# A change to a kernel

A Trainium2 kernel in raw Bass. Each change is traced through the code before it is run; then its result is given, and at the end why.

## The inputs

From the reference program:

~~~python
D_MODEL = 1024
BATCH = 1
SEQ = 1024
DEPTH = 2
DEC_BATCH = 8
DEC_SEQ = 8
PAST_LEN = 256
PAGE_SIZE = 128
N_A = DEPTH // 2
N_B = DEPTH - N_A
CONV_WIDTH = 3
WINDOWS = (128, 512, 2048)
DILATIONS = (1, 4, 16)
N_ATTN_GROUPS = 3
HEADS_PER_GROUP = 8
HEAD_DIM = D_MODEL // HEADS_PER_GROUP
N_KV_HEADS = HEADS_PER_GROUP
KV_WIDTH = N_KV_HEADS * HEAD_DIM
Q_WIDTH = N_ATTN_GROUPS * HEADS_PER_GROUP * HEAD_DIM
WINDOW_MAX = max(WINDOWS)
ROPE_THETA = 10000.0
MOE_GROUPS = 4
EXPERTS_PER_GROUP = 4
N_EXPERTS = MOE_GROUPS * EXPERTS_PER_GROUP
EXPERT_TOP_K = 2
D_EXPERT = D_MODEL // 2
EXPERT_BLOCK = 128
RMS_EPS = 1e-6
NEG_BIG = -1e30
kernel_name = 'yoco_shortconv_dilated_swa_hmoe_step'
_drawn_inputs = setup_inputs
def setup_inputs(seed: int = 0) -> dict:
    key = jax.random.key(seed)
    ks = jax.random.split(key, 24)
    def nrm(k, shape, scale):
        return jax.random.normal(k, shape, jnp.float32) * scale
    w_buf = min(WINDOW_MAX, PAST_LEN)
    return {
        'x_prompt': nrm(ks[0], (BATCH, SEQ, D_MODEL), 1.0),
        'x_sample': nrm(ks[1], (DEC_BATCH, DEC_SEQ, D_MODEL), 1.0),
        'cache_k': nrm(ks[2], (DEC_BATCH, w_buf, N_KV_HEADS, HEAD_DIM), 1.0),
        'cache_v': nrm(ks[3], (DEC_BATCH, w_buf, N_KV_HEADS, HEAD_DIM), 1.0),
        'state_conv': nrm(ks[4], (N_A, DEC_BATCH, CONV_WIDTH - 1, D_MODEL), 1.0),
        'norm_mix': 1.0 + nrm(ks[5], (DEPTH, D_MODEL), 0.02),
        'norm_ffn': 1.0 + nrm(ks[6], (DEPTH, D_MODEL), 0.02),
        'norm_kv': 1.0 + nrm(ks[7], (D_MODEL,), 0.02),
        'norm_final': 1.0 + nrm(ks[8], (D_MODEL,), 0.02),
        'conv_w_in': nrm(ks[9], (N_A, D_MODEL, 3 * D_MODEL), D_MODEL ** -0.5),
        'conv_kernel': nrm(ks[10], (N_A, CONV_WIDTH, D_MODEL), CONV_WIDTH ** -0.5),
        'conv_w_out': nrm(ks[11], (N_A, D_MODEL, D_MODEL), D_MODEL ** -0.5),
        'attn_w_q': nrm(ks[12], (N_B, D_MODEL, Q_WIDTH), D_MODEL ** -0.5),
        'attn_w_kv': nrm(ks[13], (D_MODEL, 2 * KV_WIDTH), D_MODEL ** -0.5),
        'attn_w_o': nrm(ks[14], (N_B, KV_WIDTH, D_MODEL), KV_WIDTH ** -0.5),
        'router_group_w': nrm(ks[15], (DEPTH, D_MODEL, MOE_GROUPS), D_MODEL ** -0.5),
        'router_group_b': nrm(ks[16], (DEPTH, MOE_GROUPS), 0.01),
        'router_expert_w': nrm(ks[17], (DEPTH, D_MODEL, N_EXPERTS), D_MODEL ** -0.5),
        'router_expert_b': nrm(ks[18], (DEPTH, N_EXPERTS), 0.01),
        'expert_w1': nrm(ks[19], (DEPTH, N_EXPERTS, D_MODEL, D_EXPERT), D_MODEL ** -0.5),
        'expert_w3': nrm(ks[20], (DEPTH, N_EXPERTS, D_MODEL, D_EXPERT), D_MODEL ** -0.5),
        'expert_w2': nrm(ks[21], (DEPTH, N_EXPERTS, D_EXPERT, D_MODEL), D_EXPERT ** -0.5),
    }
def setup_inputs(seed=0):
    import zlib
    import numpy as np
    out = dict(_drawn_inputs(seed))
    spreads = {}
    factors = {'norm_kv': 2.85, 'norm_final': 2.98, 'router_group_b': 3.779, 'router_expert_b': 3.31}
    for name, (base, spread) in spreads.items():
        noise = np.random.default_rng([zlib.crc32(name.encode()), seed]).standard_normal(out[name].shape)
        drawn = base * np.exp(spread * noise) if base else spread * noise
        out[name] = jnp.asarray(drawn.astype(out[name].dtype))
    for name, factor in factors.items():
        out[name] = (out[name] * factor).astype(out[name].dtype)
    return out
~~~

## The kernel

This version passes the check below. Parts that the changes do not touch are left out, as marked.

~~~python
import math
from contextlib import ExitStack
import numpy as np
import concourse.bass as bass
from concourse import mybir
F32 = mybir.dt.float32
F32R = mybir.dt.float32r
I32 = mybir.dt.int32
ALU = mybir.AluOpType
ACT = mybir.ActivationFunctionType
AX = mybir.AxisListType
D = 1024
SEQ = 1024
DEC_B, DEC_S = 8, 8
NSMP = DEC_B * DEC_S
NTOK = SEQ + NSMP
P = 128
TILES = (NTOK + P - 1) // P
NPAD = TILES * P
DK = D // P
PAST = 256
WINDOW_KEYS = 128
GROUPS = 3
HEADS = 8
HD = 128
NE = 16
# ... lines 27 to 32 left out
MBLK = (2 * NTOK + NE * (P - 1)) // P
# ... lines 34 to 37 left out
ROUTE = EG + NE
ONE = 1
def begin(eng, *sems):
    for s in sems:
        for one in s if isinstance(s, list) else [s]:
            eng.sem_inc(one, ONE)
# ... lines 44 to 53 left out
    def sb(self, name, shape, dt=F32):
        return self.stack.enter_context(self.nc.sbuf_tensor(self.tag + name, shape, dt))
# ... lines 56 to 59 left out
def stage_load(nc, G, A, W):
    S = G.sem
    W.x_ready = [S(f"ld_x{u}") for u in range(TILES // 3)]
    W.w_ready, c_ready, zeroed = S("ld_w"), S("ld_const"), S("ld_zeroed")
# ... lines 64 to 84 left out
def stage_norm(nc, G, tag, xh, xl, keep=None, W=None, early=None):
    S = G.sem
    squares, var_ok, root_ok, rstd_ok, rows_ok, tr_ok, high_ok, low_ok, kept, w_scaled, w_high = (
# ... lines 88 to 91 left out
    rows = c.sb("rows", [P, 3, D])
    SETS = TILES // 3
    junk = c.ps("junk", [P, 2, 512])
    tp = [c.ps(f"tp{u}", [P, DK, P]) for u in range(3)]
    parts = [slice(i * 3, i * 3 + 3) for i in range(SETS)] if W is not None else [slice(0, TILES)]
    with nc.Block() as block:
        if keep is not None:
            @block.sync
            def _(sp):
                to, source, sem = early
# ... lines 102 to 116 left out
        def _(act):
# ... lines 118 to 128 left out
            else:
                for i in range(SETS):
                    act.wait_ge(W.x_ready[i], (16 if i < SETS - 1 else 32) + ONE)
                    for t in range(i * 3, i * 3 + 3):
                        if t >= 1:
                            act.wait_ge(squares, t + ONE)
                        act.activation(junk[:, :, :].rearrange("p a n -> p (a n)"), G.h[:, t, :], ACT.Square,
                                       accum_out=G.ssq[:, t:t + 1]).then_inc(squares, 1)
# ... lines 137 to 145 left out
        def _(dve):
# ... lines 147 to 154 left out
            def low_part(t):
                dve.wait_ge(high_ok, t + 1 + ONE)
                dve.tensor_tensor(xl[:, :, t * P:(t + 1) * P], tp[t % 3][:, :, :], xh[:, :, t * P:(t + 1) * P].bitcast(F32),
                                  ALU.subtract).then_inc(low_ok, 1)
# ... lines 159 to 171 left out
        def _(pe):
            begin(pe, tr_ok)
            def transposes(t, u):
                pe.wait_ge(rows_ok, t + 1 + ONE)
                for k in range(DK):
                    mm = pe.transpose(tp[u][:, k, :], rows[:, u, k * P:(k + 1) * P], G.ident[:, :])
                mm.then_inc(tr_ok, 1)
# ... lines 179 to 185 left out
def stage_conv(nc, G, A, xh, xl, W, zT, w_out):
    S = G.sem
    w_ready = [S(f"cv_w_ready{u}") for u in range(2)]
    cb_ok, u_ok = ([S(f"cv_{n}{v}") for v in range(2)] for n in ("copied", "gated"))
    small_ready, scaled, high_ok, low_ok, prod_ok, chain, last_ok, stored, zero_ok, z_ok = (S("cv_" + n) for n in (
# ... lines 191 to 198 left out
    wh, wl = W.wh, W.wl
# ... lines 200 to 208 left out
    with nc.Block() as block:
# ... lines 210 to 236 left out
        def _(pool):
# ... lines 238 to 240 left out
            pool.memset(zT[:, :, NTOK:], 0.0).then_inc(zero_ok, 1)
            g = G.gcol[:, GAIN_MIX0, :].unsqueeze(2).to_broadcast([P, DK, 3 * P])
            def prepare(f, u, turn):
# ... lines 244 to 248 left out
                pool.tensor_tensor(wl[:, u], raw[u], wh[:, u].bitcast(F32), ALU.subtract).then_inc(low_ok, 1)
# ... lines 250 to 255 left out
        def _(pe):
            begin(pe, prod_ok)
            with pe.Fori(0, DK // 2) as i:
                for u in range(2):
                    pe.wait_ge(low_ok, i * 2 + u + ONE)
                    for n, (c0, cn) in enumerate(CHUNKS):
# ... lines 262 to 264 left out
                        for part in range(3):
                            for k in range(DK):
                                for q, (w, x) in enumerate(((wh, xh), (wh, xl), (wl, xh))):
                                    mm = pe.matmul(pp[part][m % 2][:, 0:cn], w[:, u, k, part, :], x[:, k, c0:c0 + cn],
                                                   start=(k == 0 and q == 0), stop=(k == DK - 1 and q == 2))
                        mm.then_inc(prod_ok, 1)
        @block.scalar
        def _(act):
            begin(act, cb_ok, high_ok)
            def high_part(f, u):
                act.wait_ge(scaled, f + ONE)
                act.activation(wh[:, u], raw[u], ACT.Copy).then_inc(high_ok, 1)
            def copies(i, u, n, c0, cn):
# ... lines 278 to 282 left out
                act.activation(csb[:, m % 2, 0:cn], pp[0][m % 2][:, 0:cn], ACT.Copy).then_inc(cb_ok[m % 2], 1)
# ... lines 284 to 295 left out
        def _(dve):
# ... lines 297 to 300 left out
            with dve.Fori(0, DK // 2) as i:
                for u in range(2):
# ... lines 303 to 306 left out
                    for n, (c0, cn) in enumerate(CHUNKS):
# ... lines 308 to 312 left out
                        if n == NC - 1:
                            up = dve.tensor_tensor(hist_view(u)[:, :, CONV - 1:],
                                                   q[:, w:cn].rearrange("p (b s) -> p b s", s=DEC_S),
                                                   cs[:, w:cn].rearrange("p (b s) -> p b s", s=DEC_S), ALU.mult)
                        up.then_inc(u_ok[m % 2], 1)
                    dve.wait_ge(u_ok[m % 2], i * NC + m // 2 + 1 + ONE)
                    dve.tensor_copy(last[:, bass.ds(f, 1), 0:CONV - 1], ub[:, u, SEQ:UW])
                    dve.tensor_copy(last[:, bass.ds(f, 1), CONV - 1:].rearrange("p a (b s) -> p (a b) s", s=CONV - 1),
                                    hist_view(u)[:, :, DEC_S:]).then_inc(last_ok, 1)
                    for j in range(CONV):
                        k = kc[:, bass.ds(f, 1), j]
                        for src, dst in (
                            (ub[:, u, j:j + SEQ], acc[:, 0:SEQ]),
                            (hist_view(u)[:, :, j:j + DEC_S], acc[:, SEQ:].rearrange("p (b s) -> p b s", s=DEC_S)),
                        ):
                            if j == 0:
                                op = dve.tensor_scalar(dst, src, k, None, ALU.mult)
                            else:
                                op = dve.scalar_tensor_tensor(out=dst, in0=src, scalar=k, in1=dst,
                                                              op0=ALU.mult, op1=ALU.add)
                            link(op)
                    assert link.n == LINKS
                    z = zT[:, bass.ds(f, 1), 0:NTOK].rearrange("p a n -> p (a n)")
                    dve.tensor_tensor(z, acc[:, :], z, ALU.mult).then_inc(z_ok, 1)
    c.close()
# ... lines 338 to 345 stand in the diff
    wl = c.sb("wl", [P, DK, D], F32R)
# ... lines 347 to 352 stand in the diff
        def _(sp):
            begin(sp, rest, x_ready)
            sp.dma_start(w.raw[:, w.early:, :], w.dram[:, w.early:, :]).then_inc(rest, 16)
            for who in range(2):
                sp.wait_ge(wl_ok[who], DK // 2 + ONE)
            sp.dma_start(G.h[:, 0:QT, :], A["x_prompt"].rearrange("b (t p) d -> p (b t) d", p=P)).then_inc(x_ready, 16)
            sp.dma_start(G.h[0:NSMP, QT, :], A["x_sample"].rearrange("b s d -> (b s) d")).then_inc(x_ready, 16)
        @block.gpsimd
        def _(pool):
            begin(pool, wl_ok[1], zeroed)
            for k in range(1, DK, 2):
                pool.wait_ge(wh_ok, k + 1 + ONE)
                pool.tensor_tensor(wl[:, k, :], w.raw[:, k, :], wh[:, k, :].bitcast(F32), ALU.subtract).then_inc(wl_ok[1], 1)
                pool.wait_ge(wl_ok[1], k // 2 + 1 + ONE)
            pool.memset(G.h[NSMP:P, QT, :], 0.0).then_inc(zeroed, 1)
# ... lines 368 to 439 stand in the diff
def halves(m, half):
    n = (DK, DK, DE // P)[m] // 2
    return slice(half * n, (half + 1) * n)
def stage_route(nc, G, A, tag, layer, R):
    S = G.sem
    scaled, gain_ready = S(f"{tag}_scaled"), S(f"{tag}_gain_ready")
    (var_ok, root_ok, rstd_ok, rows_ok, tr_ok, xt_ok, small_ready, logit_ok, bias_ok, chain, exp_in, exp_ok, both_ok,
     count_ok, hot_ok, tok_ok) = (S(f"{tag}_{n}") for n in (
         "var", "root", "rstd", "rows", "transposed", "xt", "small_ready", "logits", "biased", "chain", "exp_in",
         "exp", "both", "counted", "one_hot", "slot_tok"))
    stored = [S(f"{tag}_stored{u}") for u in range(3)]
    piece = S(f"{tag}_w_low_half")
    c = Ctx(nc, tag + "_")
    st = c.sb("stats", [P, 3, TILES])
    rows = c.sb("rows", [P, 3, D])
    xt = c.sb("xt", [P, 3, DK, P])
    wr = c.sb("wr", [P, DK, ROUTE])
    bias = c.sb("bias", [P, ROUTE])
    gain = c.sb("gain", [P, D])
    lg = c.sb("logits", [P, TILES, ROUTE])
    tp = [c.ps(f"tp{u}", [P, DK, P]) for u in range(3)]
    pl = [c.ps(f"pl{u}", [P, 512]) for u in range(2)]
    T = TILES
    e4 = c.sb("e4", [P, 6, T, EG])
# ... lines 464 to 471 left out
    ex = c.sb("ex", [P, 4, NE])
# ... lines 473 to 489 left out
    with nc.Block() as block:
        @block.sync
        def _(sp):
# ... lines 493 to 499 left out
            with sp.Fori(0, T // 3) as i:
                for u in range(3):
                    sp.wait_ge(rows_ok, i * 3 + u + 1 + ONE)
                    sp.dma_start(A["s_rows"][bass.ds((i * 3 + u) * P, P), :], rows[:, u, :]).then_inc(stored[u], 16)
# ... lines 504 to 511 left out
        def _(act):
# ... lines 513 to 515 left out
            def copy_out(t, u):
                act.wait_ge(tr_ok, t + 1 + ONE)
                act.activation(xt[:, u], tp[u][:, :, :], ACT.Copy).then_inc(xt_ok, 1)
# ... lines 519 to 524 left out
            def high(m):
                act.wait_ge(R.raw_ready[m], 16 + ONE)
                for half in range(2):
                    k = halves(m, half)
                    act.activation(R.wh[m][:, k, :], R.raw[m][:, k, :], ACT.Copy).then_inc(R.hi_ok[m], 1)
            high(0)
            act.wait_ge(exp_in, 1 + ONE)
            act.activation(exp_t[:, 1], exp_t[:, 0], ACT.Exp).then_inc(exp_ok, 1)
            act.wait_ge(exp_in, 2 + ONE)
            act.activation(e2, ge, ACT.Exp).then_inc(exp_ok, 1)
            high(1)
        @block.gpsimd
        def _(pool):
            begin(pool, R.lo_ok, piece)
            for m in range(2):
                for half in range(2):
                    k = halves(m, half)
                    pool.wait_ge(R.hi_ok[m], half + 1 + ONE)
# ... lines 543 to 551 left out
        def _(pe):
            begin(pe, tr_ok, logit_ok, count_ok, tok_ok)
            pe.wait_ge(small_ready, 16 * 5 + ONE)
            def transposes(t, u):
                pe.wait_ge(rows_ok, t + 1 + ONE)
                for k in range(DK):
                    mm = pe.transpose(tp[u][:, k, :], rows[:, u, k * P:(k + 1) * P], G.ident[:, :])
                mm.then_inc(tr_ok, 1)
            def logits(t, u):
                pe.wait_ge(xt_ok, t + 1 + ONE)
                pe.wait_ge(bias_ok, t + ONE)
                for k in range(DK):
                    mm = pe.matmul(pl[0][:, 0:ROUTE], xt[:, u, k, :], wr[:, k, :], start=(k == 0), stop=(k == DK - 1))
                mm.then_inc(logit_ok, 1)
# ... lines 566 to 579 left out
            for t in range(T):
                rows_in = P if t < T - 1 else NTOK - P * (T - 1)
                for k in range(2):
                    pe.wait_ge(hot_ok, n + 1 + ONE)
                    mm = pe.matmul(pl[1][:, 256:256 + MBLK], hr[0:rows_in, n % 2, :], hb[0:rows_in, n % 2, :],
                                   start=(n == 0), stop=(n == 2 * T - 1))
                    mm.then_inc(tok_ok, 1)
                    n += 1
        @block.vector
        def _(dve):
            dve.memset(ones[:, :], 1.0)
            begin(dve, var_ok, rstd_ok, rows_ok, scaled, bias_ok, exp_in, both_ok, hot_ok, chain)
            dve.tensor_scalar(st[:, 0, :], G.ssq[:, :], 1.0 / D, EPS, ALU.mult, ALU.add).then_inc(var_ok, 1)
# ... lines 593 to 595 left out
            def scale_rows(t, u):
                dve.tensor_scalar(rows[:, u, :], G.h[:, bass.ds(t, 1), :].rearrange("p a d -> p (a d)"),
                                  st[:, 2, bass.ds(t, 1)], None, ALU.mult).then_inc(scaled, 1)
                dve.wait_ge(scaled, t + 1 + ONE)
                dve.tensor_tensor(rows[:, u, :], rows[:, u, :], gain[:, :], ALU.mult).then_inc(rows_ok, 1)
            def add_bias(t):
                dve.wait_ge(logit_ok, t + 1 + ONE)
                dve.tensor_tensor(lg[:, bass.ds(t, 1), :].rearrange("p a n -> p (a n)"), pl[0][:, 0:ROUTE],
                                  bias[:, :], ALU.add).then_inc(bias_ok, 1)
# ... lines 605 to 689 left out
def stage_experts(nc, G, A, tag, layer, R):
    S = G.sem
# ... lines 692 to 700 left out
    HK = DE // P
    raw, raw_ready = R.raw, R.raw_ready
    wh = R.wh + [c.sb("wh_w2", [P, HK, D], F32R)]
    wl = R.wl + [c.sb("wl_w2", [P, HK, D], F32R)]
# ... lines 705 to 714 left out
    tp = c.ps("tp", [P, DK, P])
# ... lines 716 to 718 left out
    py = c.ps("py", [P, 2, 512])
# ... lines 720 to 915 left out
def stage_combine_out(nc, G, A, tag, R):
    S = G.sem
    got = [S(f"{tag}_gathered{u}") for u in range(3)]
    stored = [S(f"{tag}_stored{u}") for u in range(3)]
    first, done, sq, var_ok, root_ok, rstd_ok, out_ok, g_ready = (S(f"{tag}_{n}") for n in (
        "first", "added", "squares", "var", "root", "rstd", "out", "gain"))
    c = Ctx(nc, tag + "_")
    y = [[c.sb(f"y{u}{k}", [P, D]) for k in range(2)] for u in range(3)]
    junk = c.sb("junk", [P, 2, D])
    st = c.sb("stats", [P, 3, TILES])
    g = c.sb("gain", [P, D])
    rows = c.sb("rows", [P, 3, D])
    SETS = TILES // 3
    def rows_of(t):
        return P if t < TILES - 1 else NTOK - P * (TILES - 1)
# ... lines 931 to 993 left out
def layer_moe(nc, G, A, layer):
    R = Ctx(nc, f"moe{layer}_")
# ... lines 996 to 1002 left out
    R.wh, R.wl = ([X.sb(f"{part}_{m}", [P, DK, DE], F32R) for m in ("w1", "w3")] for part in ("high", "low"))
# ... lines 1004 to 1009 left out
def after(eng, sem, n):
    if n > 0:
        eng.wait_ge(sem, n)
# ... lines 1013 to 1015 left out
SMP_KEYS = PAST + NEWK
SLOTS = 1 + GROUPS
K_SLOT, Q_SLOT = 0, 1
QT = SEQ // P
PAIRS = 4
NSLOT = HEADS * SLOTS
class WeightRing:
    def __init__(self, G, c):
        S = G.sem
# ... lines 1025 to 1027 left out
        self.wh = c.sb("wh", [P, 2, DK, P], F32R)
        self.wl = c.sb("wl", [P, 2, DK, P], F32R)
# ... lines 1030 to 1041 left out
    def low(self, pool, q, to=None, high=None):
        pool.wait_ge(self.high_ok, q + 1)
        to = self.wl[:, q % 2] if to is None else to
        high = self.wh[:, q % 2] if high is None else high
        pool.tensor_tensor(to, self.raw[:, q % 2], high.bitcast(F32), ALU.subtract).then_inc(self.low_ok, 1)
def stage_values(nc, G, A, R, xh, xl, ring):
    S = G.sem
# ... lines 1049 to 1062 left out
    tp = [c.ps(f"tp{u}", [P, DK, P]) for u in range(2)]
    pv = [c.ps(f"pv{u}", [P, VH]) for u in range(4)]
    def rows_of(t):
        return P if t < TILES - 1 else NTOK - P * (TILES - 1)
    with nc.Block() as block:
# ... lines 1068 to 1114 left out
            def square(t):
                act.wait_ge(done, t + 1)
                act.activation(y[:, t % 2, 1, :], G.h[:, t, :], ACT.Square, accum_out=G.ssq[:, t:t + 1]).then_inc(sq, 1)
# ... lines 1118 to 1191 left out
        def _(pe):
            def transposes(t):
                pe.wait_ge(rows_ok, t + 1)
                after(pe, low_ok, t - 1)
                for k in range(DK):
                    mm = pe.transpose(tp[t % 2][:, k, :], y[:, t % 2, 0, k * P:(k + 1) * P], G.ident[:, :])
                mm.then_inc(tr_ok, 1)
            def values(i):
# ... lines 1200 to 1203 left out
                for k in range(DK):
# ... lines 1205 to 1208 left out
                    mm = pe.matmul(pv[i % 4][:, :], xh[:, k, rows], wvl[:, k, :], start=False, stop=(k == DK - 1))
# ... lines 1210 to 1237 left out
def stage_heads(nc, G, A, xh, xl, H, ring):
    S = G.sem
    c = H.c
    NC = len(CHUNKS)
    TL = group_tiles()
    NT = len(TL)
# ... lines 1244 to 1258 left out
    half = c.sb("half", [P, 384])
# ... lines 1260 to 1279 left out
    with nc.Block() as block:
        @block.sync
        def _(sp):
# ... lines 1283 to 1303 left out
            def rows_out(e, g):
# ... lines 1305 to 1310 left out
                og = A["s_og"][g, :, e, :]
# ... lines 1312 to 1326 left out
            for h in range(HEADS + 1):
# ... lines 1328 to 1344 left out
                if h == HEADS - 1:
                    sp.wait_ge(k_stored, 16 * (HEADS - 1))
                    sp.wait_ge(pv_ok, NSTEP * (HEADS - 1))
                    src = A["s_h"].rearrange("(t p) d -> p t d", p=P)
# ... lines 1349 to 1366 left out
        def _(pe):
            def project(x, part):
                q, n = divmod(x, NC)
                c0, cn = CHUNKS[n]
                if part == 0:
                    pe.wait_ge(ring.low_ok, q + 1)
                    after(pe, part_ok, x - 1)
                for k in PARTS[part]:
                    for m, (w, v) in enumerate(((ring.wh, xh), (ring.wh, xl), (ring.wl, xh))):
                        mm = pe.matmul(pj[x % 2][:, 0:cn], w[:, q % 2, k, :], v[:, k, c0:c0 + cn],
                                       start=(k == 0 and m == 0), stop=(k == DK - 1 and m == 2))
                if part == len(PARTS) - 1:
                    mm.then_inc(proj_ok, 1)
            def scores(e, a):
# ... lines 1381 to 1386 left out
                if a < NT:
                    g, t, rows, keys, _ = TL[a]
                    mm = pe.matmul(out[:, 0:width(a)], rows(hT[:, e % 2, Q_SLOT + g, :]), keys(kT), start=True, stop=True)
                else:
                    if a == NT:
                        pe.wait_ge(q_ok, (e + 1) * GROUPS)
# ... lines 1393 to 1397 left out
                    mm = pe.matmul(out[:, PAST:SMP_KEYS], qs[:, e % 2, b0:b0 + 4, :].rearrange("p b q -> p (b q)"), kT[:, SEQ:],
                                   start=True, stop=True)
                mm.then_inc(sc_ok, 1)
            def p_transposes(e, a):
                m = e * NSTEP + a
                pe.wait_ge(exp_ok, m + 1)
                after(pe, pt_ok, m - 1)
                for b in range(-(-width(a) // P)):
                    w = min(P, width(a) - b * P)
                    mm = pe.transpose(ppt[m % 2][0:w, b, :], pr[:, m % 3, b * P:b * P + w], G.ident[:, :])
                mm.then_inc(pt_ps, 1)
            def weighted(e, a):
# ... lines 1410 to 1415 left out
                if a < NT:
# ... lines 1417 to 1419 left out
                    for b, key in enumerate(keys):
                        mm = pe.matmul(out, pt[:, m % 3, b, :], vb[:, g, key, :], start=(b == 0), stop=(b == len(keys) - 1))
                else:
# ... lines 1423 to 1425 left out
                    for j in range(4):
                        for k in range(PAST // P):
                            mm = pe.matmul(out[32 * j:32 * j + 32, :], pt[:, m % 3, k, 32 * j:32 * j + 32],
                                           vc[:, (a - NT) * 4 + j, k, :], start=False, stop=(k == PAST // P - 1),
                                           skip_group_check=True)
                mm.then_inc(pv_ok, 1)
# ... lines 1432 to 1441 left out
        def _(act):
            def high_part(q):
                if q < NSLOT:
                    act.wait_ge(ring.scaled, q + 1)
                    act.wait_ge(proj_ok, (q - 1) * NC)
                    act.activation(ring.wh[:, q % 2], ring.raw[:, q % 2], ACT.Copy).then_inc(ring.high_ok, 1)
                else:
                    act.wait_ge(ring.ready[q % 2], 16 * (q // 2 + 1))
                    act.wait_ge(proj_ok, NSLOT * NC)
                    act.activation(H.wh[:, q - NSLOT, :], ring.raw[:, q % 2].rearrange("p k n -> p (k n)"), ACT.Copy)\
                        .then_inc(ring.high_ok, 1)
            def exp(e, a):
                m = e * NSTEP + a
                act.wait_ge(masked, m + 1)
                after(act, pt_ps, m - 2)
                act.activation(pr[:, m % 3, 0:width(a)], sc[:, m % 2, 0:width(a)], ACT.Exp, bias=stat(a, 0), scale=-1.0,
                               accum_out=stat(a, 1)).then_inc(exp_ok, 1)
# ... lines 1459 to 1467 left out
            def evict(e, b):
                act.wait_ge(pv_ok, e * NSTEP + min((b + 1) * PAIRS, NSTEP))
                bank = po[(e * NBATCH + b) % 2]
                if b < NBATCH - 1:
                    g, t = TL[b * PAIRS][:2]
                    act.activation(ob[:, g, t:t + PAIRS, 0:HD], bank[:, :].rearrange("p (t c) -> p t c", c=HD),
                                   ACT.Copy).then_inc(ev_ok, 1)
# ... lines 1475 to 1493 left out
        def _(dve):
            dve.wait_ge(table_ready, 16 * 5)
            HALF = HD // 2
            def rope(x):
# ... lines 1498 to 1506 left out
                dve.tensor_tensor(half[0:HALF, 0:cn], bank[HALF:, 0:cn], sin[HALF:, c0:c0 + cn], ALU.mult)
                dve.tensor_tensor(half[HALF:, 0:cn], bank[0:HALF, 0:cn], sin[0:HALF, c0:c0 + cn], ALU.mult).then_inc(part_ok, 1)
                dve.wait_ge(part_ok, x + 1)
                dve.tensor_tensor(dst, dst, half[:, 0:cn], ALU.add).then_inc(rope_ok, 1)
                if s != K_SLOT and n == NC - 1:
                    dve.wait_ge(rope_ok, x + 1)
                    dve.tensor_copy(qs[:, h % 2, :, (s - Q_SLOT) * DEC_S:(s - Q_SLOT + 1) * DEC_S],
                                    hT[:, h % 2, s, SEQ:].rearrange("p (b n) -> p b n", n=DEC_S)).then_inc(q_ok, 1)
            def mask(e, a):
                m = e * NSTEP + a
                w = width(a)
                if a < NT:
                    g, t = TL[a][:2]
                    add = pair[:, :] if g == 2 else band[:, 2 * P - w:]
                else:
                    g, t, add = GROUPS, a - NT, smask[:, a - NT, :]
                dve.wait_ge(sc_ok, m + 1)
                after(dve, exp_ok, m - 1)
                if t == 0:
                    after(dve, o_stored[g], (16, 32, 16, 32)[g] * e)
                dve.sem_inc(passed, 1)
                dve.tensor_tensor_reduce(out=sc[:, m % 2, 0:w], in0=psc[m % 2][:, 0:w], in1=add, scale=-SCALE, scalar=3.0e38,
                                         op0=ALU.add, op1=ALU.min, accum_out=stat(a, 0)).then_inc(masked, 1)
            for h in range(HEADS + 1):
                for w in range(WIN):
                    if h < HEADS and w % len(PARTS) == len(PARTS) - 1:
                        rope(h * SLOTS * NC + w // len(PARTS))
                    if h >= 1 and 0 <= w - 1 < NSTEP:
                        mask(h - 1, w - 1)
# ... lines 1536 to 1543 stand in the diff
    df = c.sb("df", [P, 2, GROUPS, HEADS])
    ex = c.sb("ex", [P, 2, GROUPS, HEADS])
    den = c.sb("den", [P, 2, 3, HEADS])
    orow = c.sb("orow", [P, 2, HEADS, HD])
    term = c.sb("term", [P, HEADS, HD])
    oh = c.sb("oh", [P, 2, HEADS, P], F32R)
    ol = c.sb("ol", [P, 2, HEADS, P], F32R)
# ... lines 1551 to 1591 stand in the diff
                        link(dve.tensor_tensor(orow[0:n, u], og[0:n, u, g, :, 0:HD], w, ALU.mult))
                    else:
                        link(dve.tensor_tensor(term[0:n], og[0:n, u, g, :, 0:HD], w, ALU.mult))
                        add = dve.tensor_tensor(orow[0:n, u], orow[0:n, u], term[0:n], ALU.add)
                        if g == 1:
# ... lines 1597 to 1613 stand in the diff
            for t in range(2, TILES):
                merge(t)
                low_part(t - 1)
                finish(t - 2)
            low_part(TILES - 1)
            finish(TILES - 2)
# ... lines 1620 to 1642 stand in the diff
            for t in range(TILES):
                if t + 1 < TILES:
                    transposes(t + 1)
# ... lines 1646 to 1663 stand in the diff
            high_part(0)
            for t in range(2, TILES):
                exp(t)
                high_part(t - 1)
                square(t - 2)
            high_part(TILES - 1)
            square(TILES - 2)
            square(TILES - 1)
    c.close()
def layer_attention(nc, G, A, R):
    H = Ctx(nc, "la_")
    ring = WeightRing(G, H)
    wide = Ctx(nc, "lb_")
    xh = wide.sb("xh", [P, DK, NPAD], F32R)
    xl = wide.sb("xl", [P, DK, NPAD], F32R)
    wide.close()
    late = Ctx(nc, "lo_")
    H.wh = late.sb("wh", [P, HEADS, D], F32R)
    H.wl = late.sb("wl", [P, HEADS, D], F32R)
    late.close()
    room = Ctx(nc, "lr_")
    room.sb("room", [P, 2 * DK * NPAD])
    H.h_ready = [G.sem(f"h_ready{n}") for n in range(2)]
    H.low_ok = ring.low_ok
    stage_values(nc, G, A, R, xh, xl, ring)
    H.c = Ctx(nc, "hd_")
    H.cos = H.c.sb("cos", [P, NTOK])
    H.sin = H.c.sb("sin", [P, NTOK])
    H.band = H.c.sb("band", [P, 2 * P])
    H.pair = H.c.sb("pair", [P, P])
    H.smask = H.c.sb("smask", [P, 2, SMP_KEYS])
# ... lines 1695 to 1699 left out
def build(nc, A):
    G = Ctx(nc)
    sems = []
    def new_sem(name):
        sems.append(nc.alloc_semaphore(name))
# ... lines 1705 to 1709 left out
    G.sem = new_sem
    G.h = G.sb("h", [P, TILES, D])
    G.ssq = G.sb("ssq", [P, TILES])
    G.ident = G.sb("ident", [P, P])
    G.gcol = G.sb("gcol", [P, N_GAINS, DK])
    layer_conv(nc, G, A)
    R = layer_moe(nc, G, A, 0)
# ... lines 1717 to 1719 left out
    R = layer_moe(nc, G, A, 1)
# ... lines 1721 to 1724 left out
def layer_conv(nc, G, A):
    c = Ctx(nc, "lc_")
    zT = c.sb("zT", [P, DK, NPAD])
    cx = Ctx(nc, "lx_")
    W = cx
    W.wh = cx.sb("wh", [P, 2, DK, 3, P], F32R)
    W.wl = cx.sb("wl", [P, 2, DK, 3, P], F32R)
# ... lines 1732 to 1751 left out
def _constants(np):
    f = np.float32
    half = HD // 2
# ... lines 1755 to 1763 left out
    row = np.arange(P)
# ... lines 1765 to 1791 left out
def kernel(**inputs):
# ... lines 1793 to 1815 left out
    A = {}
    for name, a in arrays.items():
        A[name] = nc.dram_tensor("in_" + name, a.shape, _mybir.dt.from_np(a.dtype), kind="ExternalInput").ap()
    for name, shape in _OUTS.items():
        A[name] = nc.dram_tensor("out_" + name, shape, _mybir.dt.float32, kind="ExternalOutput").ap()
    A["s_rows"] = nc.dram_tensor("s_rows", (NPAD, D), _mybir.dt.float32).ap()
    A["s_h"] = nc.dram_tensor("s_h", (NPAD, D), _mybir.dt.float32).ap()
    A["s_ys"] = nc.dram_tensor("s_ys", (MBLK * P, D), _mybir.dt.float32).ap()
    A["s_og"] = nc.dram_tensor("s_og", (GROUPS, SEQ, HEADS, HD + 2), _mybir.dt.float32).ap()
# ... lines 1825 to 1836 left out
~~~

## The check

Each version is built for the chip and then run in the instruction-level simulator with its race detector on. The run must end, and the outputs must be finite and agree with the reference within bounds. A version can fail by a data race, a semaphore race, a deadlock, NaN or inf, wrong values, a read of memory that it has not written, or a refusal by the build. The simulator fills memory that was never written with NaN and refuses most reads of bytes that still belong to an earlier tile.

## Change 1, to the kernel above

~~~diff
--- before.py
+++ after.py
@@ -338,8 +338,10 @@
 def stage_project(nc, G, A, tag, zT, w):
     S = G.sem
     wl_ok = [S(f"{tag}_w_low_{who}") for who in ("vector", "pool")]
-    rest, wh_ok, zh_ok, zl_ok, prod, added, sq, zeroed = (S(f"{tag}_{n}") for n in (
-        "rest", "w_high", "z_high", "z_low", "product", "added", "squares", "zeroed"))
+    rest, wh_ok, zh_ok, zl_ok, prod, added, sq, zeroed, upper_ok, lower_ok = (S(f"{tag}_{n}") for n in (
+        "rest", "w_high", "z_high", "z_low", "product", "added", "squares", "zeroed", "tail_upper", "tail_lower"))
+    TAIL = NTOK - P * (TILES - 1)
+    ORDER = list(range(TILES - 2)) + [TILES - 1, TILES - 2]
     x_ready = S(f"{tag}_x_ready")
     c = Ctx(nc, tag + "_")
     wh = c.sb("wh", [P, DK, D], F32R)
@@ -347,6 +349,7 @@
     zh = c.sb("zh", [P, 3, DK, P], F32R)
     zl = c.sb("zl", [P, 3, DK, P], F32R)
     junk = c.sb("junk", [P, D])
+    tail = c.sb("tail", [TAIL, 2, 512])
     py = [c.ps(f"py{u}", [P, 2, 512]) for u in range(3)]
     with nc.Block() as block:
         @block.sync
@@ -368,72 +371,87 @@
         @block.tensor
         def _(pe):
             begin(pe, prod)
-            def project(t, u):
-                pe.wait_ge(zl_ok, t + 1 + ONE)
+            def project(n):
+                t, u = ORDER[n], n % 3
+                pe.wait_ge(zl_ok, n + 1 + ONE)
+                if n >= 3:
+                    pe.wait_ge(added, n - 2 + ONE)
+                terms = ((zh, wh), (zl, wh), (zh, wl)) if t < TILES - 1 else ((zh, wh), (zh, wl))
                 for half in range(2):
                     cols = slice(half * 512, (half + 1) * 512)
                     for k in range(DK):
-                        if half == 0:
+                        if half == 0 and n == 0:
                             pe.wait_ge(wl_ok[k % 2], k // 2 + 1 + ONE)
-                        for q, (a, b) in enumerate(((zh, wh), (zl, wh), (zh, wl))):
+                        for q, (a, b) in enumerate(terms):
                             mm = pe.matmul(py[u][:, half, :], a[:, u, k, :], b[:, k, cols],
-                                           start=(k == 0 and q == 0), stop=(k == DK - 1 and q == 2))
+                                           start=(k == 0 and q == 0), stop=(k == DK - 1 and q == len(terms) - 1))
                 mm.then_inc(prod, 1)
-            for u in range(3):
-                project(u, u)
-            with pe.Fori(0, TILES // 3 - 1) as i:
-                for u in range(3):
-                    pe.wait_ge(added, i * 3 + u + 1 + ONE)
-                    project(i * 3 + u + 3, u)
+            for n in range(TILES):
+                project(n)
         @block.vector
         def _(dve):
-            begin(dve, added, zl_ok, wl_ok[0])
-            def low_part(t, u):
-                dve.wait_ge(zh_ok, t + 1 + ONE)
-                dve.tensor_tensor(zl[:, u], zT[:, :, bass.ds(t * P, P)], zh[:, u].bitcast(F32), ALU.subtract).then_inc(zl_ok, 1)
-            def finish(t, u):
-                dve.wait_ge(prod, t + 1 + ONE)
-                row = G.h[:, bass.ds(t, 1), :].rearrange("p a d -> p (a d)")
-                dve.tensor_tensor(row, py[u][:, :, :].rearrange("p a n -> p (a n)"), row, ALU.add).then_inc(added, 1)
-            low_part(0, 0)
+            begin(dve, added, zl_ok, wl_ok[0], upper_ok)
+            def low_part(n):
+                t, u = ORDER[n], n % 3
+                dve.wait_ge(zh_ok, n + 1 + ONE)
+                if t < TILES - 1:
+                    dve.tensor_tensor(zl[:, u], zT[:, :, t * P:(t + 1) * P], zh[:, u].bitcast(F32), ALU.subtract).then_inc(zl_ok, 1)
+                else:
+                    dve.tensor_tensor(zh[:, u, :, TAIL:], zT[:, :, t * P:NTOK], zh[:, u, :, 0:TAIL].bitcast(F32), ALU.subtract)\
+                        .then_inc(zl_ok, 1)
+            def finish(n):
+                t, u = ORDER[n], n % 3
+                dve.wait_ge(prod, n + 1 + ONE)
+                product = py[u][:, :, :].rearrange("p a n -> p (a n)")
+                if t < TILES - 1:
+                    dve.tensor_tensor(G.h[:, t, :], product, G.h[:, t, :], ALU.add).then_inc(added, 1)
+                    return
+                row = G.h[0:TAIL, t, :]
+                dve.tensor_tensor(row, product[0:TAIL], row, ALU.add).then_inc(upper_ok, 1)
+                dve.wait_ge(upper_ok, 1 + ONE)
+                dve.wait_ge(lower_ok, 1 + ONE)
+                dve.tensor_tensor(row, tail[:, :, :].rearrange("p a n -> p (a n)"), row, ALU.add).then_inc(added, 1)
+            low_part(0)
             for k in range(0, DK, 2):
                 dve.wait_ge(wh_ok, k + 1 + ONE)
                 dve.tensor_tensor(wl[:, k, :], w.raw[:, k, :], wh[:, k, :].bitcast(F32), ALU.subtract).then_inc(wl_ok[0], 1)
-            for u in range(1, 3):
-                low_part(u, u)
+            low_part(1)
+            low_part(2)
             dve.wait_ge(x_ready, 32 + ONE)
             dve.wait_ge(zeroed, 1 + ONE)
-            with dve.Fori(0, TILES // 3 - 1) as i:
-                for u in range(3):
-                    finish(i * 3 + u, u)
-                    low_part(i * 3 + u + 3, u)
-            for t in range(TILES - 3, TILES):
-                finish(t, t % 3)
+            for n in range(TILES):
+                finish(n)
+                if n + 3 < TILES:
+                    low_part(n + 3)
         @block.scalar
         def _(act):
-            begin(act, wh_ok, zh_ok, sq)
-            def high_part(t, u):
-                act.activation(zh[:, u], zT[:, :, bass.ds(t * P, P)], ACT.Copy).then_inc(zh_ok, 1)
-            def square(t):
-                act.wait_ge(added, t + 1 + ONE)
-                act.wait_ge(sq, t + ONE)
-                act.activation(junk[:, :], G.h[:, bass.ds(t, 1), :], ACT.Square,
-                               accum_out=G.ssq[:, bass.ds(t, 1)]).then_inc(sq, 1)
-            high_part(0, 0)
+            begin(act, wh_ok, zh_ok, sq, lower_ok)
+            def high_part(n):
+                t, u = ORDER[n], n % 3
+                if n >= 3:
+                    act.wait_ge(prod, n - 2 + ONE)
+                c1 = min((t + 1) * P, NTOK)
+                act.activation(zh[:, u, :, 0:c1 - t * P], zT[:, :, t * P:c1], ACT.Copy).then_inc(zh_ok, 1)
+            def square(n):
+                t, u = ORDER[n], n % 3
+                if t == TILES - 1:
+                    act.wait_ge(prod, n + 1 + ONE)
+                    act.activation(tail[:, :, :], py[u][TAIL:2 * TAIL, :, :], ACT.Copy).then_inc(lower_ok, 1)
+                act.wait_ge(added, n + 1 + ONE)
+                act.wait_ge(sq, n + ONE)
+                act.activation(junk[:, :], G.h[:, t, :], ACT.Square, accum_out=G.ssq[:, t:t + 1]).then_inc(sq, 1)
+            high_part(0)
             act.wait_ge(w.ready, 32 + ONE)
             for k in range(DK):
                 if k == w.early:
                     act.wait_ge(rest, 16 + ONE)
                 act.activation(wh[:, k, :], w.raw[:, k, :], ACT.Copy).then_inc(wh_ok, 1)
-            for u in range(1, 3):
-                high_part(u, u)
-            with act.Fori(0, TILES // 3 - 1) as i:
-                for u in range(3):
-                    act.wait_ge(prod, i * 3 + u + 1 + ONE)
-                    high_part(i * 3 + u + 3, u)
-                    square(i * 3 + u)
-            for t in range(TILES - 3, TILES):
-                square(t)
+            high_part(1)
+            high_part(2)
+            for n in range(TILES):
+                if n + 3 < TILES:
+                    high_part(n + 3)
+                square(n)
     c.close()
 def expert_weights(A, layer, m):
     return A[("expert_w1", "expert_w3", "expert_w2")[m]][layer].rearrange("e (k p) n -> e p k n", p=P)
@@ -1536,8 +1554,11 @@
 def stage_merge(nc, G, A, H):
     S = G.sem
     og_ready = [S(f"mg_rows_ready{u}") for u in range(2)]
-    diff_ok, exp_ok, chain, rows_ok, tr_ok, oh_ok, ol_ok, prod, added, sq = (S("mg_" + n) for n in (
-        "diff", "exp", "chain", "rows", "transposed", "o_high", "o_low", "product", "added", "squares"))
+    diff_ok, exp_ok, chain, rows_ok, tr_ok, oh_ok, ol_ok, prod, added, sq, upper_ok, lower_ok = (S("mg_" + n) for n in (
+        "diff", "exp", "chain", "rows", "transposed", "o_high", "o_low", "product", "added", "squares", "tail_upper",
+        "tail_lower"))
+    TAIL = NTOK - P * (TILES - 1)
+    ORDER = list(range(TILES - 2)) + [TILES - 1, TILES - 2]
     c = Ctx(nc, "mg_")
     wh, wl = H.wh, H.wl
     og = c.sb("og", [P, 2, GROUPS, HEADS, HD + 2])
@@ -1551,41 +1572,43 @@
     tp = [c.ps(f"tp{u}", [P, HEADS, P]) for u in range(2)]
     py = [c.ps(f"py{u}", [P, 2, 512]) for u in range(2)]
     junk = c.sb("junk", [P, D])
+    tail = c.sb("tail", [TAIL, 2, 512])
     def rows_of(t):
         return P if t < TILES - 1 else NTOK - P * (TILES - 1)
     with nc.Block() as block:
         @block.sync
         def _(sp):
-            for t in range(TILES):
-                after(sp, rows_ok, t - 1)
+            for m, t in enumerate(ORDER):
+                after(sp, rows_ok, m - 1)
                 for g in range(GROUPS):
                     if t < QT:
-                        sp.dma_start(og[:, t % 2, g], A["s_og"][g, t * P:(t + 1) * P]).then_inc(og_ready[t % 2], 16)
+                        sp.dma_start(og[:, m % 2, g], A["s_og"][g, t * P:(t + 1) * P]).then_inc(og_ready[m % 2], 16)
                     else:
                         src = A["s_os"].rearrange("t (j g n) h c -> g (t j) n (h c)", j=4, g=4)[g]
                         for b in range(DEC_B):
-                            sp.dma_start(og[b * DEC_S:(b + 1) * DEC_S, t % 2, g].rearrange("p h c -> p (h c)"), src[b])\
-                                .then_inc(og_ready[t % 2], 16)
+                            sp.dma_start(og[b * DEC_S:(b + 1) * DEC_S, m % 2, g].rearrange("p h c -> p (h c)"), src[b])\
+                                .then_inc(og_ready[m % 2], 16)
         @block.vector
         def _(dve):
             link = Chain(dve, chain, -ONE)
-            def merge(t):
-                u, n = t % 2, rows_of(t)
+            def merge(m):
+                t = ORDER[m]
+                u, n = m % 2, rows_of(t)
                 nmax = og[0:n, u, :, :, HD]
                 low, dn, rc = (den[0:n, u, i] for i in range(3))
-                loads = (t // 2 + 1) * GROUPS if t < QT else t // 2 * GROUPS + GROUPS * DEC_B
+                loads = sum(GROUPS if tile < QT else GROUPS * DEC_B for tile in ORDER[u:m + 1:2])
                 dve.wait_ge(og_ready[u], 16 * loads)
                 link(dve.tensor_tensor(low, nmax[:, 0], nmax[:, 1], ALU.min))
                 link(dve.tensor_tensor(low, low, nmax[:, 2], ALU.min))
                 dve.tensor_tensor(df[0:n, u], low.unsqueeze(1).to_broadcast([n, GROUPS, HEADS]), nmax,
                                   ALU.subtract).then_inc(diff_ok, 1)
-                dve.wait_ge(exp_ok, t + 1)
+                dve.wait_ge(exp_ok, m + 1)
                 link(dve.tensor_tensor(df[0:n, u], ex[0:n, u], og[0:n, u, :, :, HD + 1], ALU.mult))
                 link(dve.tensor_tensor(dn, df[0:n, u, 0], df[0:n, u, 1], ALU.add))
                 link(dve.tensor_tensor(dn, dn, df[0:n, u, 2], ALU.add))
                 link(dve.reciprocal(rc, dn))
                 link(dve.tensor_tensor(ex[0:n, u], ex[0:n, u], rc.unsqueeze(1).to_broadcast([n, GROUPS, HEADS]), ALU.mult))
-                after(dve, tr_ok, t - 1)
+                after(dve, tr_ok, m - 1)
                 for g in range(GROUPS):
                     w = ex[0:n, u, g].unsqueeze(2).to_broadcast([n, HEADS, HD])
                     if g == 0:
@@ -1597,17 +1620,28 @@
                             link(add)
                         else:
                             add.then_inc(rows_ok, 1)
-            def low_part(t):
-                u, n = t % 2, rows_of(t)
-                dve.wait_ge(oh_ok, t + 1)
-                dve.tensor_tensor(ol[:, u, :, 0:n], tp[u][:, :, 0:n], oh[:, u, :, 0:n].bitcast(F32), ALU.subtract).then_inc(ol_ok, 1)
-            def finish(t):
+            def low_part(m):
+                t = ORDER[m]
+                u, n = m % 2, rows_of(t)
+                dve.wait_ge(oh_ok, m + 1)
+                to = ol[:, u] if t < TILES - 1 else oh[:, u, :, TAIL:]
+                dve.tensor_tensor(to, tp[u][:, :, 0:n], oh[:, u, :, 0:n].bitcast(F32), ALU.subtract).then_inc(ol_ok, 1)
+            def finish(m):
+                t = ORDER[m]
                 n = rows_of(t)
-                dve.wait_ge(prod, t + 1)
-                if t in (0, 4):
-                    dve.wait_ge(H.h_ready[t // 4], 16)
+                dve.wait_ge(prod, m + 1)
+                if m == 0:
+                    dve.wait_ge(H.h_ready[0], 16)
+                if m == 4:
+                    dve.wait_ge(H.h_ready[1], 16)
                 row = G.h[0:n, t, :]
-                dve.tensor_tensor(row, py[t % 2][0:n].rearrange("p a n -> p (a n)"), row, ALU.add).then_inc(added, 1)
+                add = dve.tensor_tensor(row, py[m % 2][0:n].rearrange("p a n -> p (a n)"), row, ALU.add)
+                if t == TILES - 1:
+                    add.then_inc(upper_ok, 1)
+                    dve.wait_ge(upper_ok, 1)
+                    dve.wait_ge(lower_ok, 1)
+                    add = dve.tensor_tensor(row, tail[:, :, :].rearrange("p a n -> p (a n)"), row, ALU.add)
+                add.then_inc(added, 1)
             merge(0)
             merge(1)
             low_part(0)
@@ -1620,23 +1654,24 @@
             finish(TILES - 1)
         @block.tensor
         def _(pe):
-            def transposes(t):
-                u, n = t % 2, rows_of(t)
-                pe.wait_ge(rows_ok, t + 1)
-                after(pe, ol_ok, t - 1)
+            def transposes(m):
+                u, n = m % 2, rows_of(ORDER[m])
+                pe.wait_ge(rows_ok, m + 1)
+                after(pe, ol_ok, m - 1)
                 for k in range(HEADS):
                     mm = pe.transpose(tp[u][:, k, 0:n], orow[0:n, u, k, :], G.ident[0:n, 0:n])
                 mm.then_inc(tr_ok, 1)
-            def project(t):
-                u, n = t % 2, rows_of(t)
-                pe.wait_ge(ol_ok, t + 1)
-                after(pe, added, t - 1)
+            def project(m):
+                u = m % 2
+                pe.wait_ge(ol_ok, m + 1)
+                after(pe, added, m - 1)
+                pairs = ((oh, wh), (ol, wh), (oh, wl)) if ORDER[m] < TILES - 1 else ((oh, wh), (oh, wl))
                 for half in range(2):
                     cols = slice(half * 512, (half + 1) * 512)
-                    terms = [(k, a, b) for k in range(HEADS) for a, b in ((oh, wh), (ol, wh), (oh, wl))]
-                    for m, (k, a, b) in enumerate(terms):
-                        mm = pe.matmul(py[u][0:n, half, :], a[:, u, k, 0:n], b[:, k, cols],
-                                       start=(m == 0), stop=(m == len(terms) - 1))
+                    terms = [(k, a, b) for k in range(HEADS) for a, b in pairs]
+                    for n, (k, a, b) in enumerate(terms):
+                        mm = pe.matmul(py[u][:, half, :], a[:, u, k, :], b[:, k, cols],
+                                       start=(n == 0), stop=(n == len(terms) - 1))
                 mm.then_inc(prod, 1)
             pe.wait_ge(H.low_ok, NSLOT + DK)
             transposes(0)
@@ -1646,18 +1681,22 @@
                 project(t)
         @block.scalar
         def _(act):
-            def exp(t):
-                n = rows_of(t)
-                act.wait_ge(diff_ok, t + 1)
-                act.activation(ex[0:n, t % 2], df[0:n, t % 2], ACT.Exp).then_inc(exp_ok, 1)
-            def high_part(t):
-                n = rows_of(t)
-                act.wait_ge(tr_ok, t + 1)
-                after(act, prod, t - 1)
-                act.activation(oh[:, t % 2, :, 0:n], tp[t % 2][:, :, 0:n], ACT.Copy).then_inc(oh_ok, 1)
-            def square(t):
-                act.wait_ge(added, t + 1)
-                after(act, sq, t)
+            def exp(m):
+                n = rows_of(ORDER[m])
+                act.wait_ge(diff_ok, m + 1)
+                act.activation(ex[0:n, m % 2], df[0:n, m % 2], ACT.Exp).then_inc(exp_ok, 1)
+            def high_part(m):
+                n = rows_of(ORDER[m])
+                act.wait_ge(tr_ok, m + 1)
+                after(act, prod, m - 1)
+                act.activation(oh[:, m % 2, :, 0:n], tp[m % 2][:, :, 0:n], ACT.Copy).then_inc(oh_ok, 1)
+            def square(m):
+                t = ORDER[m]
+                if t == TILES - 1:
+                    act.wait_ge(prod, m + 1)
+                    act.activation(tail[:, :, :], py[m % 2][TAIL:2 * TAIL, :, :], ACT.Copy).then_inc(lower_ok, 1)
+                act.wait_ge(added, m + 1)
+                after(act, sq, m)
                 act.activation(junk[:, :], G.h[:, t, :], ACT.Square, accum_out=G.ssq[:, t:t + 1]).then_inc(sq, 1)
             exp(0)
             exp(1)
~~~

### Trace

1. The diff, hunk by hunk.
 - `stage_project` head: adds semaphores `upper_ok`, `lower_ok`, plus `TAIL` and `ORDER`.
 - Buffer: adds `tail` [TAIL, 2, 512] in SBUF.
 - Bodies: the PE, DVE and ACT loops are unrolled over position n. Tile 8 packs high and low columns in one `zh` slot and uses two matmul terms; its product halves are added through `tail`.
 - `stage_merge` head: the same semaphores, `ORDER` and `tail`.
 - SP: `og` slots and `og_ready` go by m.
 - `merge`, `low_part`, `finish`: indexed by m; tile 8's low part goes into `oh`.
 - PE: full 128-column products, two terms for tile 8.
 - ACT: indexed by m, plus a copy of the lower product half.

2. Numbers. NTOK = 1088 and TILES = 9, so TAIL = 1088 - 1024 = 64. ORDER = [0,1,2,3,4,5,6,8,7]; tile 8 sits at position 7 and tile 7 at position 8. 2*TAIL = 128, so the packed slot is exactly full.

3. Arithmetic of the packed tile. ACT writes `zh[:, 1, :, 0:64]` from `zT[:, :, 1024:1088]`; DVE writes `zh[:, 1, :, 64:]` as z minus high. Terms (zh,wh),(zh,wl) give product rows 0..63 = high·(wh+wl) and rows 64..127 = low·(wh+wl). Their sum is the former three terms plus low·wl, so it is at least as exact. `start` is at k=0,q=0 and `stop` at k=7,q=1 through `len(terms) - 1`. Each half is its own bank, with one accumulation group open in it.

4. Could the new `zh` writes overrun a reader? At n=7, `act.wait_ge(prod, n - 2 + ONE)` means five products, positions 0..4; position 4 was slot 1's last user. DVE writes its half after `zh_ok` reaches 8+ONE, which follows that wait. PE reads after `zl_ok` 8+ONE, which DVE's write increments after ACT's. At n=3 the wait is prod 1 (position 0, slot 0), and at n=8 prod 6 (position 5, slot 2). `zl` slot 2 at n=8 is written after `finish(5)`, which waited for prod 6. Both halves are ordered.

5. `py` in the first stage. `pe.wait_ge(added, n - 2 + ONE)`: n=3 needs `finish(0)`, n=7 needs `finish(4)`, n=8 needs `finish(5)`, each the former user of its slot. Nothing writes `py[1]` after position 7. The weight waits now occur only at n=0, half 0; by k=7 both `wl_ok` entries have been waited to 4+ONE, so later tiles see complete weights. `wh` is covered because each `wl` part waited for `wh_ok`.

6. Does the tail exchange hang? DVE at `finish(7)` waits prod 8, does the upper add, waits upper 1+ONE, then lower 1+ONE. ACT's `square(7)` waits prod 8, copies `py[1][64:128]`, increments `lower_ok`, and only then waits added 8. ACT reaches it after `square(6)`, needing added 7, which `finish(6)` supplied earlier. `lower_ok` begins in ACT and `upper_ok` in DVE, each once, so each reaches 2 as waited. No cycle.

7. Operands of the tail steps. ACT reads PSUM partitions 64..127 and writes SBUF 0..63. In `rope`, DVE moves `bank[HALF:, ...]` to `half[0:HALF, ...]`; for ACT the Trainium skill does not state a ban on differing starts, and 64 is a quadrant start. The upper add has one PSUM input. The second add has `tail` and `row`, both SBUF starting at partition 0. `tail` is wholly written by the copy before `lower_ok`.

8. Is the simultaneous ACT and DVE access to `py[1]` a bank conflict? DVE takes partitions 0..63 (quadrants 0 and 1), ACT takes 64..127 (quadrants 2 and 3). The Trainium skill's PSUM page says that even two reads collide within one bank × quadrant, while different quadrants of one bank run clean. PE meanwhile writes `py[2]`, another bank. The split at 64 keeps this legal.

9. Rows 64..127 of `G.h` tile 8 are no longer written by DVE. `pool.memset(G.h[NSMP:P, QT, :], 0.0)` fills them, and DVE waits `zeroed` before any `finish`; the later `added` carries that to ACT's full-height square. The values stay zero, as they were with zero padding in `zT`.

10. Merge loads. m=7 uses slot 1 after `rows_ok` 6, so merge 5 is done with it. `ORDER[1:8:2]` = tiles 1,3,5,8 gives 9+24 = 33 loads. m=6 gives 12. m=8: `ORDER[0:9:2]` = 0,2,4,6,7 gives 15, all full tiles. The counts match what SP issues.

11. Merge packing. `high_part(7)` waits prod 6, so positions 0..5 are finished and `oh` slot 1 is free. `low_part(7)` waits `oh_ok` 8 and writes `oh[:, 1, :, 64:]` from `tp[1][:, :, 0:64]`; the shapes are [128, 8, 64] on all sides. The product reads 128 columns, all written. For full tiles `ol[:, u]` is whole, as `n` = 128. The renamed inner `n` does not shadow the position `m`.

12. Merge tail order. DVE ends with low_part(8), finish(7), finish(8); ACT with high_part(8), square(7), square(8). `high_part(8)` needs tr_ok 9 and prod 7; PE issues transposes(8) before project(7). project(7) needs ol_ok 8 and added 6; project(8) needs ol_ok 9 and added 7. `lower_ok` comes from square(7) before its `added` wait. The semaphores have no ONE here, and both waits are for 1. `py[1]` has no later writer. `h_ready[1]` is taken at m=4, before tile 8 at m=7. It closes.

13. Space. `tail` costs 4 KiB. First stage: h 36, zT 36, wh+wl 64, zh+zl 24, junk 4, ident 0.5, tail 4, about 168.5 KiB against about 208. Merge: h and ident 36.5, ring about 24, room 72, own buffers about 61 with `tail`, about 194. Context closings in part lie in omitted lines, as do the total of semaphores and any releasing of them; four are added.

14. Weighing: no fault found in either stage. The riskiest new access is ACT's read of `py[...][TAIL:2 * TAIL]` beside DVE's read of `[0:TAIL]`; the quadrant boundary at 64 and the `lower_ok` wait close it. What remains is the unseen semaphore and space totals. The forecast is a pass.

Verdict before the run: it passes the check (chance of passing: 85 in 100).

### Result

The version passed the check. It also gave the right result on a Trainium2 chip.

## Why change 1 passed

A near version read memory that it had not written, or went out of bounds:

~~~text
RuntimeError: Attempt to read data for sbuf tensor po_zh (id: 24) accessed memory that's potentially conflicting with
  - lx_xh (line 55, 
~~~

From that version to this one:

~~~diff
--- before.py
+++ after.py
@@ -447,7 +447,7 @@
                     act.wait_ge(rest, 16 + ONE)
                 act.activation(wh[:, k, :], w.raw[:, k, :], ACT.Copy).then_inc(wh_ok, 1)
+            high_part(1)
+            high_part(2)
             for n in range(TILES):
-                if n < 2:
-                    high_part(n + 1)
                 if n + 3 < TILES:
                     high_part(n + 3)
~~~

`zh_ok` only counts. `low_part(n)` waits for `n + 1 + ONE` and then reads slot `n % 3`, so ACT must issue `high_part` in position order. The place most easily broken is the start, where the loop runs three positions ahead. `high_part(1)` and `high_part(2)` before `for n in range(TILES)` keep the order 0, 1, 2, 3 onward.

The near version issued them inside the loop. Trip 0 gave `high_part(1)`, `high_part(3)`, `square(0)`; `high_part(2)` came only in trip 1. `high_part(3)` refills slot 0, yet its increment is the third, so `low_part(2)`, waiting for `zh_ok` 3 + ONE, is released while slot 2 has never been written. Its bytes still belong to `lx_xh`, as the refusal on `po_zh` says. The message names no instruction; `low_part(2)` is the likely reader, since `project(2)` needs its `zl_ok`.

The deciding rule, that a count vouches for a slot only if producers increment in the order consumers count, comes from the code; the refusal of another tile's bytes comes from the checker. The packed tail holds too: DVE and ACT read `py[1]` in different quadrants, which the Trainium skill's PSUM page measures as clean, and `lower_ok` orders `tail`. The chip run was right. The near version on a chip is not run.

The trace in hindsight. Step 4 comes nearest: it closes slot reuse with `act.wait_ge(prod, n - 2 + ONE)` and reads `zh_ok` as naming a position, but never lists ACT's issue order, on which the first three counts depend. Steps 7, 8 and 11 close the packed tail. Step 13 rested on left-out lines for context closings and the semaphore total; the build settles both. The result also settles step 7's doubt about ACT reading partitions 64..127 and writing 0..63.

To carry over. When a loop is unrolled with a prologue and look-ahead and one semaphore counts fills of rotating slots, list the producer's calls in issue order and check that the nth increment fills the slot the nth wait reads.
